# A change to a kernel

A Trainium2 kernel in raw Bass. Each change is traced through the code before it is run; then its result is given, and at the end why.

## The inputs

From the reference program:

~~~python
D_MODEL = 1024
BATCH = 1
SEQ = 256
DEPTH = 4
DEC_BATCH = 8
DEC_SEQ = 8
PAST_LEN = 1024
PAGE_SIZE = 128
N_HEADS = 16
HEAD_DIM = D_MODEL // N_HEADS
D_FF = 2816
RMS_EPS = 1e-6
ROPE_THETA = 10000.0
N_MIXERS = 4
LAYER_PATTERN = ('chunk_mlp', 'swa', 'short_conv', 'nsa')
CM_WIDTH = D_MODEL
CM_CHUNK = 128
CM_GROUPS = 4
SWA_KV_HEADS = 2
SWA_WINDOW = 128
SC_WIDTH = D_MODEL
SC_CONV_W = 3
NSA_KV_HEADS = 2
NSA_CMP_LEN = 32
NSA_CMP_STRIDE = 16
NSA_CMP_HIDDEN = 256
NSA_SEL_LEN = 64
NSA_SEL_TOP = 16
NSA_WINDOW = 128
NSA_Q_BLOCK_PROMPT = 64
NSA_Q_BLOCK_SAMPLE = 1
NEG_INF = -1e30
FORCE_SCORE = 1e9
kernel_name = 'hybrid_chunkmlp_swa_shortconv_nsa_decode_step'
_drawn_inputs = setup_inputs
def setup_inputs(seed: int = 0) -> dict:
    key = jax.random.key(seed)
    ks = iter(jax.random.split(key, 32))
    def nrm(shape, scale):
        return jax.random.normal(next(ks), shape, jnp.float32) * scale
    n_pages = PAST_LEN // PAGE_SIZE
    n_used = DEC_BATCH * n_pages
    n_pool = n_used + n_used // 4
    qd = N_HEADS * HEAD_DIM
    page_table = jax.random.permutation(next(ks), n_pool)[:n_used].reshape(DEC_BATCH, n_pages).astype(jnp.int32)
    return {
        'x_prompt': nrm((BATCH, SEQ, D_MODEL), 1.0),
        'x_sample': nrm((DEC_BATCH, DEC_SEQ, D_MODEL), 1.0),
        'cache_swa_kv': nrm((DEC_BATCH, SWA_WINDOW, 2, SWA_KV_HEADS, HEAD_DIM), 1.0),
        'state_conv': nrm((DEC_BATCH, SC_CONV_W - 1, SC_WIDTH), 1.0),
        'cache_nsa_kv': nrm((n_pool, PAGE_SIZE, 4, NSA_KV_HEADS, HEAD_DIM), 1.0),
        'cache_nsa_win_kv': nrm((DEC_BATCH, NSA_WINDOW, 2, NSA_KV_HEADS, HEAD_DIM), 1.0),
        'page_table': page_table,
        'norm_g': 1.0 + nrm((DEPTH, 3, D_MODEL), 0.05),
        'final_norm_g': 1.0 + nrm((D_MODEL,), 0.05),
        'ffn_in': nrm((DEPTH, 2, D_MODEL, 2 * D_FF), D_MODEL ** -0.5),
        'ffn_out': nrm((DEPTH, 2, D_FF, D_MODEL), D_FF ** -0.5),
        'cm_w_in': nrm((D_MODEL, 2 * CM_WIDTH), D_MODEL ** -0.5),
        'cm_norm_g': 1.0 + nrm((CM_WIDTH,), 0.05),
        'cm_w_s': nrm((CM_GROUPS, CM_CHUNK, CM_CHUNK), CM_CHUNK ** -0.5),
        'cm_b_s': 1.0 + nrm((CM_GROUPS, CM_CHUNK), 0.1),
        'cm_w_out': nrm((CM_WIDTH, D_MODEL), CM_WIDTH ** -0.5),
        'swa_w_qkv': nrm((D_MODEL, qd + 2 * SWA_KV_HEADS * HEAD_DIM), D_MODEL ** -0.5),
        'swa_sinks': nrm((N_HEADS,), 1.0),
        'swa_w_o': nrm((qd, D_MODEL), qd ** -0.5),
        'sc_w_in': nrm((D_MODEL, 3 * SC_WIDTH), D_MODEL ** -0.5),
        'sc_conv_w': nrm((SC_CONV_W, SC_WIDTH), SC_CONV_W ** -0.5),
        'sc_w_out': nrm((SC_WIDTH, D_MODEL), SC_WIDTH ** -0.5),
        'nsa_w_in': nrm((D_MODEL, qd + 6 * NSA_KV_HEADS * HEAD_DIM + 3 * N_HEADS), D_MODEL ** -0.5),
        'nsa_cmp_w1': nrm((2, NSA_CMP_LEN, HEAD_DIM, NSA_CMP_HIDDEN), (NSA_CMP_LEN * HEAD_DIM) ** -0.5),
        'nsa_cmp_pe': nrm((2, NSA_CMP_LEN, HEAD_DIM), 0.5),
        'nsa_cmp_w2': nrm((2, NSA_CMP_HIDDEN, HEAD_DIM), NSA_CMP_HIDDEN ** -0.5),
        'nsa_w_o': nrm((qd, D_MODEL), qd ** -0.5),
    }
def setup_inputs(seed=0):
    import zlib
    import numpy as np
    out = dict(_drawn_inputs(seed))
    spreads = {}
    factors = {}
    for name, (base, spread) in spreads.items():
        noise = np.random.default_rng([zlib.crc32(name.encode()), seed]).standard_normal(out[name].shape)
        drawn = base * np.exp(spread * noise) if base else spread * noise
        out[name] = jnp.asarray(drawn.astype(out[name].dtype))
    for name, factor in factors.items():
        out[name] = (out[name] * factor).astype(out[name].dtype)
    return out
~~~

## The kernel

This version passes the check below. Parts that the changes do not touch are left out, as marked.

~~~python
from contextlib import ExitStack
import numpy as np
import concourse.bass as bass
from concourse import mybir
F32 = mybir.dt.float32
F32R = mybir.dt.float32r
I32 = mybir.dt.int32
ACT = mybir.ActivationFunctionType
ALU = mybir.AluOpType
AX = mybir.AxisListType
P = 128
D = 1024
# ... lines 13 to 15 left out
T = NP_TOK + NS_TOK
NB, NQ = 8, 8
# ... lines 18 to 34 left out
def const_tables():
    c = {}
    eye = np.eye(P, dtype=np.float32)
    c["ident"] = eye
# ... lines 39 to 47 left out
    pos = np.concatenate([np.arange(NP_TOK), np.tile(PAST + np.arange(NQ), NB)]).astype(np.float32)
# ... lines 49 to 59 left out
    c["m_new"] = np.concatenate([np.where((k // NQ == b) & (k % NQ <= s), 0.0, NEG) for b in range(NB)], 1)
# ... lines 61 to 83 left out
def program(nc, A, O, schedule):
    ctx = ExitStack()
    with ctx:
# ... lines 87 to 103 left out
        x_hi = sb("x_hi", [P, KT, T], F32R)
# ... lines 105 to 122 left out
        kcmp_s = sb("kcmp_s", [P, NB, 64])
        pages = sb("page_table", [1, NB * NPAGES], I32)
        vcmp_s = sb("vcmp_s", [64, NB, P])
# ... lines 126 to 129 left out
        sc_prev = sb("sc_prev", [P, KT, 2 * NB])
# ... lines 131 to 135 left out
        bank = [ctx.enter_context(nc.psum_tensor(f"bank{i}", [P, 512], F32)) for i in range(8)]
# ... lines 137 to 158 left out
        def cst(name):
            a, n = COLS[name]
            return const[:, a:a + n]
# ... lines 162 to 172 left out
        std_ready = sem("std_ready")
# ... lines 174 to 257 left out
        def pe_norm(pe, norm):
            pe.wait_ge(ssum_step, 17 * norm + 17)
            if norm:
                pe.wait_ge(std_ready, norm)
            pe.matmul(bank[4][:, 0:T], cst("ones"), ssum[:, :], start=True, stop=True).then_inc(stat_ready, 1)
        def pe_in(pe, st):
            n0, g0, norm = st["n0"], st["g0"], st["norm"]
            def chunk(c, i=0, operand=None):
                one = n0 + c in narrow
                for half in range(1 if one else 2):
                    n, g = n0 + c, g0 + 2 * c + half
                    mm = pe_half(pe, n, half, g, x_hi, x_lo, i=i, step=2, gstep=4, operand=operand if half == 0 else None)
# ... lines 270 to 292 left out
        def act_std(act, norm):
# ... lines 294 to 296 left out
            act.activation(std[:, :], bank[4][:, 0:T], ACT.Sqrt, bias=cst("eps"), scale=1.0 / D).then_inc(std_ready, 1)
        def act_x_hi(act, norm, m):
            act.activation(x_hi[:, bass.ds(m, 1), :], x[:, bass.ds(m, 1), :], ACT.Copy,
# ... lines 300 to 333 left out
        def dve_rstd(dve, norm):
            dve.wait_ge(std_ready, norm + 1)
            dve.reciprocal(rstd[:, :], std[:, :]).then_inc(rstd_ready, 1)
            dve.wait_ge(rstd_ready, norm + 1)
        def dve_x_lo(dve, norm, m):
            dve.scalar_tensor_tensor(out=x_lo[:, bass.ds(m, 1), :], in0=x[:, bass.ds(m, 1), :],
                                     scalar=gains[:, norm, bass.ds(m, 1)], in1=x_hi[:, bass.ds(m, 1), :].bitcast(F32),
# ... lines 341 to 432 left out
        def pe_final(pe):
            pe.wait_ge(ssum_step, 17 * final_norm + 17)
            pe.wait_ge(std_ready, final_norm)
            pe.matmul(bank[4][:, 0:T], cst("ones"), ssum[:, :], start=True, stop=True).then_inc(stat_ready, 1)
# ... lines 437 to 444 left out
        for st in stages:
# ... lines 446 to 517 left out
        def act_cm_in(act, st):
# ... lines 519 to 533 left out
            for c in range(6):
# ... lines 535 to 540 left out
                if c == 4:
                    act.wait_ge(vstat_ready, 1)
                    act.activation(vstd[:, 0:2], bank[7][:, 0:2], ACT.Sqrt, bias=cst("eps"), scale=1.0 / D)
                    act.activation(vstd[0:NS_TOK, 2:3], bank[7][0:NS_TOK, 2:3], ACT.Sqrt, bias=cst("eps")[0:NS_TOK, :], scale=1.0 / D)
                    act.activation(vstd_s[:, :], bank[7][:, NS_TOK:2 * NS_TOK], ACT.Sqrt, bias=cst("eps"), scale=1.0 / D)                        .then_inc(vstd_ready, 1)
# ... lines 546 to 558 left out
        def dve_cm_in(dve, st):
            n0, g0 = st["n0"], st["g0"]
            def scales():
# ... lines 562 to 567 left out
                tri = cst("tri").rearrange("p (a j) -> p a j", a=1).broadcast_to([P, 4, P])
# ... lines 569 to 571 left out
                tri = cst("tri")[0:NS_TOK, 0:NS_TOK].rearrange("p (a j) -> p a j", a=1).broadcast_to([NS_TOK, 4, NS_TOK])
# ... lines 573 to 635 left out
        def pe_cm(pe, st):
            n0, g0, norm = st["n0"], st["g0"], st["norm"]
            def turned(m):
# ... lines 639 to 641 left out
                for c in range(3):
                    w = P if c < 2 else NS_TOK
                    t = pe.transpose(bank[5 + m % 2][0:w, P * c:P * c + P], cm_v[:, m, P * c:P * c + w], cst("ident"))
                t.then_inc(vt_turned, 1)
            def squares():
                pe.wait_ge(vsum_step, 17)
                for c in range(3):
                    w = P if c < 2 else NS_TOK
                    pe.matmul(bank[7][0:w, c:c + 1], vsum[:, P * c:P * c + w], cst("ones")[:, 0:1], start=True, stop=True)
                pe.matmul(bank[7][:, NS_TOK:2 * NS_TOK], cst("ones"), vsum[:, NP_TOK:T], start=True, stop=True).then_inc(vstat_ready, 1)
# ... lines 652 to 661 left out
            for c in range(st["chunks"]):
                for half in range(2):
                    operand = (lambda k: pe.wait_ge(xlo_ready, KT * norm + k + 1)) if c == half == 0 else None
                    pe_half(pe, n0 + c, half, g0 + 2 * c + half, x_hi, x_lo, operand=operand).then_inc(half_used, 1)
# ... lines 666 to 674 left out
        Z_COLS = 2 + NP_TOK + NB * (NQ + 2)
        if "sc" in kinds:
# ... lines 677 to 683 left out
            sc_end = area("sc_end", [P, KT, 2 + 2 * NB])
# ... lines 685 to 723 left out
                for f in range(2):
                    m, g = 2 * (c // 3) + f, g0 + 2 * c + f
                    if c % 3 and m >= 2:
                        dve.wait_ge(z_ready, m - 1)
                    dst = (sc_b[:, m:m + 1, :], sc_c[:, f:f + 1, :], sc_h[:, f:f + 1, :])[c % 3]
                    dve_take3(dve, n0 + c, f, g, dst)
                dve_split(dve, n0 + RAW + c)
                if c % 3 == 0 and c:
                    convolve(2 * (c // 3) - 2)
                    convolve(2 * (c // 3) - 1)
            convolve(KT - 2)
            convolve(KT - 1)
            dve.tensor_copy(sc_end[:, :, 0:2], sc_z[:, :, NP_TOK:NP_TOK + 2]).then_inc(sc_kept, 1)
            dve.tensor_copy(sc_end[:, :, 2:].rearrange("p m (b s) -> p m b s", s=2),
                            sc_z[:, :, 2 + NP_TOK:].rearrange("p m (b s) -> p m b s", s=NQ + 2)[:, :, :, NQ:NQ + 2])\
                .then_inc(sc_kept, 1)
        def pool_sc_in(pool, st):
            pool.wait_ge(sc_landed, 32)
            pool.memset(sc_z[:, :, 0:2], 0.0)
            pool.tensor_copy(sc_z[:, :, 2 + NP_TOK:].rearrange("p m (b s) -> p m b s", s=NQ + 2)[:, :, :, 0:2],
                             sc_prev[:, :, :].rearrange("p m (b s) -> p m b s", s=2)).then_inc(z_clear, 1)
            pool.wait_ge(z_clear, 1)
            def by_sequence(a, s=NQ):
                return a.rearrange("p (b s) -> p b s", s=s)
            def product(m):
                f = m % 2
                pool.wait_ge(evacuated, st["g0"] + 6 * (m // 2) + 5 + f)
                pool.tensor_tensor(sc_z[:, m, 2:2 + NP_TOK], sc_c[:, f, 0:NP_TOK], sc_h[:, f, 0:NP_TOK], ALU.mult)
                pool.tensor_tensor(by_sequence(sc_z[:, m, 2 + NP_TOK:], NQ + 2)[:, :, 2:NQ + 2], by_sequence(sc_c[:, f, NP_TOK:]),
                                   by_sequence(sc_h[:, f, NP_TOK:]), ALU.mult).then_inc(z_ready, 1)
            def gated(m):
                f = m % 2
                cv = sc_cv[:, f, :]
                pool.wait_ge(cv_step, 3 * m + 3)
                if m >= 2:
                    pool.wait_ge(mixer_ready, st["mixer_base"] + m - 1)
                pool.tensor_tensor(sc_y[:, f, 0:NP_TOK], sc_b[:, m, 0:NP_TOK], cv[:, 0:NP_TOK], ALU.mult)
                pool.tensor_tensor(by_sequence(sc_y[:, f, NP_TOK:]), by_sequence(sc_b[:, m, NP_TOK:]),
                                   by_sequence(cv[:, NP_TOK + 2:], NQ + 2)[:, :, 0:NQ], ALU.mult).then_inc(sc_y_ready, 1)
            def remainder(m):
                pool.wait_ge(sc_hi, m + 1)
                pool.tensor_tensor(h_lo[:, m, :], sc_y[:, m % 2, :], h_hi[:, m, :].bitcast(F32), ALU.subtract)\
                    .then_inc(mixer_ready, 1)
            for m in range(0, KT + 2, 2):
                for step, at in ((product, m), (remainder, m - 2), (gated, m)):
                    for f in range(2):
                        if 0 <= at < KT:
                            step(at + f)
        act_primed, dve_primed, pool_primed, pe_primed = [], [], [], []
        if kinds & {"swa", "nsa"}:
            rot_turned = sem("rot_turned")
            rot_sin = sem("rot_sin")
            rot_cos = sem("rot_cos")
            rope_ready = sem("rope_ready")
            rot_s, rot_c = gate_in, up
        n_rope = 0
        for st in stages:
            st["rope"] = n_rope
            n_rope += {"swa_in": 9, "nsa_in": 10}.get(st["kind"], 0)
        def flat1(a):
# ... lines 784 to 790 stand in the diff
                    pe.wait_ge(evacuated, g0 + turns[r][0] + 1)
                    pe.wait_ge(rot_sin, st["rope"] + r + 1)
                    pe.matmul(bank[5 + r % 2][:, 0:T], cst("perm"), flat1(src), start=True, stop=True).then_inc(rot_turned, 1)
            for c in range(st["chunks"]):
                one = n0 + c in narrow
                for half in range(1 if one else 2):
                    operand = (lambda k: pe.wait_ge(xlo_ready, KT * norm + k + 1)) if c == half == 0 else None
                    pe_half(pe, n0 + c, half, g0 + 2 * c + half, x_hi, x_lo, operand=operand).then_inc(half_used, 2 if one else 1)
                if c == 0:
                    pe_norm(pe, norm)
# ... lines 801 to 806 stand in the diff
            def turned(c):
                for r, _, dst in turns_of(turns, c):
                    at = st["rope"] + r
                    dve.wait_ge(rot_turned, at + 1)
                    dve.wait_ge(rope_ready, at + 1)
                    dve.tensor_tensor(rot_s[:, r % 2, :], bank[5 + r % 2][:, 0:T], cst("sin"), ALU.mult).then_inc(rot_sin, 1)
                    dve.wait_ge(rot_sin, at + 3)
                    dve.wait_ge(rot_cos, at + 1)
                    dve.tensor_tensor(flat1(dst), rot_c[:, r % 2, :], rot_s[:, r % 2, :], ALU.add).then_inc(rope_ready, 1)
            dve_rstd(dve, st["norm"])
            for c in range(st["chunks"]):
                one = n0 + c in narrow
                for half in range(1 if one else 2):
                    dve_take3(dve, n0 + c, half, g0 + 2 * c + half, outs[2 * c + half], count=2 if one else 1)
                dve_split(dve, n0 + RAW + c)
                turned(c - 1)
                if between and c in between:
                    between[c]()
            turned(st["chunks"] - 1)
        def pool_turns(pool, st, turns):
            for r, (tile, src, _) in enumerate(turns):
                at = st["rope"] + r
                pool.wait_ge(evacuated, st["g0"] + tile + 1)
                pool.wait_ge(rope_ready, at + 1)
                pool.tensor_tensor(rot_c[:, r % 2, :], flat1(src), cst("cos"), ALU.mult).then_inc(rot_cos, 1)
        def dve_take3(dve, n, half, g, dst, i=0, step=0, gstep=0, count=1):
            dve.wait_ge(half_used, 2 * n + half + 1 + 2 * step * i)
            dve.tensor_tensor(dst, bank[g % BANKS][:, 0:T].rearrange("p (a t) -> p a t", a=1),
                              rstd[:, :].rearrange("p (a t) -> p a t", a=1), ALU.mult).then_inc(evacuated, count)
        def queries(q, t, rows, grp=None):
            return q[:, bass.ds(t, 1), rows].rearrange("p a t -> p (a t)")
        def sample_rows(q, grp, b):
            return q[HD * grp:HD * grp + HD, 0:KT, bass.ds(NP_TOK + NQ * b, NQ)]
        def sample_queries(q, b):
            return q[:, 0:KT, bass.ds(NP_TOK + NQ * b, NQ)].rearrange("p (g t) s -> p g t s", g=1).broadcast_to([P, 2, KT, NQ])
        def rounds(engine, order, steps):
            def run(r, k, now=True, ahead=True):
                for *when, u, names in order:
                    if ahead if when else now:
                        for name in names.split():
                            if name in steps:
                                at = r + 1 if when else r
                                steps[name](PRIME + 3 * at + u + 1, u, at, (k + 1) % 2 if when else k)
            run(-1, 1, now=False)
            with engine.Fori(0, 3) as j:
                for k in range(2):
                    run(2 * j + k, k)
            run(6, 0)
            run(7, 1, ahead=False)
        SWA_ROUND = (
            ("next", 0, "scores mask"), ("next", 1, "scores"), (0, "turn copies"), (1, "turn"), (2, "turn"),
            ("next", 0, "negate"), (0, "values"), ("next", 2, "scores"), (1, "copies"), ("next", 1, "mask"),
            (1, "values"), ("next", 1, "negate"), (2, "copies"), ("next", 2, "mask"),
            (0, "outs"), ("next", 0, "exps"), ("next", 2, "negate"), (0, "remainder"), (1, "outs"),
            ("next", 0, "total"), ("next", 1, "exps"), ("next", 2, "exps"),
            (2, "values"), ("next", 0, "scale"), ("next", 1, "total"), ("next", 2, "total"), (2, "outs"),
            ("next", 1, "scale"), ("next", 2, "scale"), (1, "remainder"), (2, "remainder"))
        KEYS = (2 * P, 4 * P, P + NS_TOK)
        if "swa" in kinds:
            area = Area()
            at_q = area("at_q", [P, KT, T])
            at_kv = area("at_kv", [P, 2, T])
            swa_turns = [(0, at_kv[:, 0:1, :], at_kv[:, 0:1, :])]
            swa_turns += [(2 + t, at_q[:, t:t + 1, :], at_q[:, t:t + 1, :]) for t in range(KT)]
            at_vt = area("at_vt", [P, 2, P])
            at_vs = area("at_vs", [NS_TOK, P])
            at_kc = area("at_kc", [P, NB, P])
            at_vc = area("at_vc", [P, NB, P])
            at_qst = area("at_qst", [P, 3, P])
            at_vst = area("at_vst", [P, P])
            at_p = area("at_p", [P, 3, 512])
            at_pt = area("at_pt", [P, 3, 512])
            at_mx, at_neg, at_esk, at_es, at_sum, at_rec = (area("at_" + n, [P, 3, 2])
                                                            for n in ("mx", "neg", "esk", "es", "sum", "rec"))
            at_snk = area("at_snk", [P, 3, 2])
            at_none = area("at_none", [P, 1])
            at_msk = area("at_msk", [P, P + NS_TOK])
            at_sink = area("at_sink", [P, 17])
            at_sink8 = area("at_sink8", [P, 17])
            turned_bank, out_bank = [bank[5], bank[6], bank[5]], [bank[7], bank[4], bank[7]]
            swa_landed = sem("swa_landed")
            swa_passed = sem("swa_passed")
            v_turned = sem("v_turned")
            vt_ready = sem("vt_ready")
            sink_ready = sem("sink_ready")
            q_staged = sem("q_staged")
            s_ready = sem("s_ready")
            masked = sem("masked")
            at_step = [sem(f"at_step{u}") for u in range(3)]
            vst_staged = sem("vst_staged")
            neg_ready = sem("neg_ready")
            exp_ready = sem("exp_ready")
            p_ready = sem("p_ready")
            p1_ready = [sem(f"p1_ready{u}") for u in range(2)]
            pt_turned = sem("pt_turned")
            pt_copied = sem("pt_copied")
            o_ready = sem("o_ready")
            o_hi = sem("o_hi")
            o_lo = sem("o_lo")
            pool_primed += [q_staged]
            pe_primed += [s_ready, pt_turned, o_ready]
            dve_primed += [masked, neg_ready, p_ready, o_lo]
            act_primed += [exp_ready, pt_copied, o_hi]
        def groups(u):
            return at_p[:, u, 0:KEYS[u]].rearrange("p (g j) -> p g j", g=2)
        def scores_at(u, grp):
            return bank[2 * u + grp][:, 0:P * (u + 1)]
        def sp_swa_load(sp):
            sp.wait_ge(evacuated, swa_st["g0"])
            for dst, name in ((at_kc, "swa_k"), (at_vc, "swa_v")):
                sp.dma_start(dst[:, :, :], A[name]).then_inc(swa_landed, 16)
            sp.dma_start(at_sink[:, :], A["sinks"]).then_inc(swa_landed, 16)
            sp.dma_start(O["swa_passed"], A["swa_old"][:, NQ:P, :]).then_inc(swa_passed, 16)
        def sp_swa_store(sp):
            sp.wait_ge(rope_ready, 2 + swa_st["rope"] + 9)
            sp.dma_start(O["swa_kv"], at_kv[:, :, :]).then_inc(mix_stored["swa"], 16)
        def pe_swa(pe, st):
            def turn_values():
                pe.wait_ge(evacuated, st["g0"] + 2)
                for c in range(3):
# ... lines 927 to 933 stand in the diff
                pe.wait_ge(q_staged, V)
                pe.wait_ge(masked, V - (1, 3, 2)[u])
                out, q = bank[0], at_qst[:, u, :]
                if u < 2:
                    for grp in range(2):
                        rows = slice(HD * grp, HD * grp + HD)
                        mm = pe.matmul(scores_at(u, grp), at_qst[rows, u, :], at_kv[rows, 0, 0:P * (u + 1)], start=True, stop=True)
                else:
                    pe.matmul(out[:, 0:P], q, flat1(at_kc[:, bass.ds(r, 1), :]), start=True, stop=True)
                    mm = pe.matmul(out[:, P:P + NS_TOK], q, at_kv[:, 0, NP_TOK:T], start=True, stop=True)
                mm.then_inc(s_ready, 1)
            def turn(V, u, r, k):
                pe.wait_ge(p_ready, V)
                if u < 2:
                    pe.wait_ge(p1_ready[u], r + 1)
                pe.wait_ge(pt_copied, V - (1, 3, 2)[u])
                out = turned_bank[u]
                if u < 2:
                    for m in range(2 * (u + 1)):
                        tr = pe.transpose(out[:, P * m:P * m + P], at_p[:, u, P * m:P * m + P], cst("ident"))
                else:
                    pe.transpose(out[:, 0:P], at_p[:, u, 0:P], cst("ident"))
                    tr = pe.transpose(out[0:NS_TOK, P:2 * P], at_p[:, u, P:P + NS_TOK], cst("ident"))
                tr.then_inc(pt_turned, 1)
            def values(V, u, r, k):
                pe.wait_ge(pt_copied, V)
                pe.wait_ge(o_lo, V - (1, 2, 2)[u])
                out = out_bank[u][:, 0:P]
                if u < 2:
                    for c in range(u + 1):
                        for grp in range(2):
                            rows, m = slice(HD * grp, HD * grp + HD), (u + 1) * grp + c
                            mm = pe.matmul(out[rows, :], at_vt[:, c, rows], at_pt[:, u, P * m:P * m + P],
                                           start=(c == 0), stop=(c == u))
                else:
                    pe.wait_ge(vst_staged, r + 1)
                    pe.matmul(out, at_vst[:, :], at_pt[:, u, 0:P], start=True, stop=False)
                    mm = pe.matmul(out, at_vs[:, :], at_pt[0:NS_TOK, u, P:2 * P], start=False, stop=True)
                mm.then_inc(o_ready, 1)
            rounds(pe, SWA_ROUND, dict(scores=scores, turn=turn, values=values))
        def act_swa(act, st):
            act_std(act, st["norm"])
            for c in range(3):
                act_split(act, st["n0"] + RAW + c)
            act.wait_ge(v_turned, 1)
            act.activation(at_vt[:, :, :], bank[7][:, 0:2 * P].rearrange("p (c n) -> p c n", c=2), ACT.Copy).then_inc(vt_ready, 1)
            act.activation(at_vs[:, :], bank[7][0:NS_TOK, 2 * P:3 * P], ACT.Copy).then_inc(vt_ready, 1)
            for c in range(3, st["chunks"]):
                act_split(act, st["n0"] + RAW + c)
            def exps(V, u, r, k):
                act.wait_ge(neg_ready, V)
                if u < 2:
                    parts = [groups(u)[:, grp, :] for grp in range(2)]
                else:
                    parts = [at_p[:, u, 0:KEYS[u]]]
                for c, p in enumerate(parts):
                    act.activation(p, p, ACT.Exp, bias=at_neg[:, u, c:c + 1], scale=SCALE, accum_out=at_sum[:, u, c:c + 1])
                w = len(parts)
                act.wait_ge(at_step[u], 3 * r + 1)
# ... lines 993 to 1018 left out
        def dve_swa(dve, st):
            dve_in_turning(dve, st, [at_kv[:, t:t + 1, :] for t in range(2)] + [at_q[:, t:t + 1, :] for t in range(KT)], swa_turns)
# ... lines 1021 to 1025 left out
            def mask(V, u, r, k):
# ... lines 1027 to 1029 left out
                for grp in range(1 + (u < 2)):
                    if u < 2:
                        p, scored, seen = groups(u)[:, grp, :], scores_at(u, grp), cst("m_band")[:, P - P * u:2 * P]
# ... lines 1033 to 1071 left out
        def pool_swa(pool, st):
            pool.wait_ge(evacuated, st["g0"])
            pool.tensor_copy(at_msk[:, 0:P], cst("m_old"))
            pool_turns(pool, st, swa_turns)
# ... lines 1076 to 1078 left out
            def stage_queries(V, u, r, k):
# ... lines 1080 to 1085 left out
                else:
                    pool.wait_ge(masked, V - 3)
                    pool.tensor_tensor(at_qst[:, u, :].rearrange("p (g t s) -> p g t s", g=2, s=NQ), sample_queries(at_q, r),
                                       cst("bd").rearrange("p (g t s) -> p g t s", g=2, s=NQ), ALU.mult)
                    new = cst("m_new").rearrange("p (b k) -> p b k", b=NB)[:, bass.ds(r, 1), :]
# ... lines 1091 to 1100 left out
        if "nsa" in kinds:
# ... lines 1102 to 1143 left out
            nsa_turns = [(t, n_kv[:, t:t + 1, :], n_kv[:, t:t + 1, :]) for t in (2, 4)]
            nsa_turns += [(KT + t, n_q[:, t:t + 1, :], n_qr[:, t:t + 1, :]) for t in range(KT)]
# ... lines 1146 to 1149 left out
            n_sg = r2("n_sg", [P, NB, 3])
            n_vt = [xh(f"n_vt{a}", [P, 2, P]) for a in range(2)]
            n_wk = xh("n_wk", [P, NB, P])
            n_qst = xh("n_qst", [P, 2, 2, P])
            n_wv = xl("n_wv", [P, NB, P])
# ... lines 1155 to 1186 left out
            n_lay_step = sem("n_lay_step")
# ... lines 1188 to 1190 left out
            nmasked = sem("nmasked")
# ... lines 1192 to 1208 left out
            dve_primed += [nmasked, no_lo]
# ... lines 1210 to 1397 left out
            act_gelu_past(act, 6)
            act_gelu_past(act, 7)
            act_keep_past(act, 2, 1)
            act_keep_past(act, 3, 0)
            act_keep_past(act, 3, 1)
        def sp_nsa_load(sp):
            sp.dma_start(O["win_passed"], A["win_old"][:, NQ:P, :]).then_inc(win_passed, 16)
        def sp_nsa_store(sp):
            sp.wait_ge(evacuated, nsa_st["g0"] + nsa_st["groups"])
            sp.dma_start(n_wk[:, :, :], A["win_k"]).then_inc(win_landed, 16)
            sp.dma_start(n_wv[:, :, :], A["win_v"]).then_inc(win_landed, 16)
            sp.wait_ge(nhid_turned, 2)
            with sp.Fori(0, NB // 2) as i:
                for u in range(2):
                    of_round = [sp.value_load(pages[0:1, bass.ds(2 * NPAGES * i + NPAGES * u + r, 1)], min_val=0, max_val=n_pages - 1)
                                for r in range(NPAGES)]
                    sp.wait_ge(no_ready, PRIME + 3 * (u - 1) + 6 * i)
                    for r, pg in enumerate(of_round):
                        sp.dma_start(n_sel[:, u, r:r + 1, :], A["pool_sel"][bass.ds(pg, 1)].rearrange("a p n -> p a n"))\
                            .then_inc(sel_landed[u], 16)
            sp.wait_ge(rope_ready, 2 + nsa_st["rope"] + 10)
            sp.dma_start(O["nsa_kv"], n_kv[:, :, :]).then_inc(mix_stored["nsa"], 16)
        NSA_ROUND = (
            (2, "inverse"), (0, "values"), (2, "exps block_probs importance"), (0, "remainder"), (2, "block_scores"),
            (1, "turn"), (2, "block_mask"), ("next", 0, "scores"), (0, "outs"), (2, "select"),
            ("next", 0, "mask maxima"), (2, "sel_inverse"), ("next", 0, "negate"), (1, "copies values"),
            (2, "sel_exps scale"), ("next", 0, "exps"), (1, "outs"), ("next", 1, "mask"), (2, "copies"),
            (1, "remainder"), ("next", 1, "scores"), (2, "turn"), ("next", 1, "exps"), ("next", 2, "keep"),
            ("next", 1, "maxima"), ("next", 2, "scores"), ("next", 1, "negate"), ("next", 0, "inverse gate scale"),
            ("next", 2, "mask negate"), ("next", 1, "inverse"), (2, "outs"), ("next", 1, "gate scale"),
            ("next", 0, "turn copies"), (2, "remainder values"))
        def pe_nsa(pe, st):
            hid_bank = (bank[7], bank[4])
            def hidden():
                pe.wait_ge(w1_landed, 16)
                pe.wait_ge(pairs_ready, 4)
                pe.wait_ge(std_ready, st["norm"] + 1)
                for kv in range(2):
                    for pp in range(16):
                        pairs = n_pairs[:, kv, :, :].rearrange("p g n -> p (g n)")[:, pp:pp + N_STRIDE * (HROWS - 1) + 1:N_STRIDE]
                        mm = pe.matmul(hid_bank[kv][0:HROWS, 0:256], pairs, w1_new[:, kv, pp, :], start=(pp == 0), stop=(pp == 15))
                    mm.then_inc(nhid_ready, 1)
            def turn_hidden():
                for kv in range(2):
                    pe.wait_ge(nhid_copied, kv + 1)
                    for ht in range(2):
                        tr = pe.transpose(hid_bank[kv][:, 256 + 32 * ht:256 + 32 * ht + HROWS], n_hrow[:, kv, P * ht:P * ht + P],
                                          cst("ident")[0:HROWS, 0:HROWS])
                    tr.then_inc(nhid_turned, 1)
            def lay():
                pe.wait_ge(gates_ready, 1)
                pe.wait_ge(nhid_gelu, 4)
                for c in range(2):
                    pe.transpose(bank[7][:, P * c:P * c + P], n_gates[:, 0, P * c:P * c + P], cst("ident"))
                for k in range(3):
                    pe.matmul(bank[7][:, 320 + NS_TOK * k:320 + NS_TOK * (k + 1)], cst("row_of")[:, P * k:P * k + P],
                              n_gates[:, 0, NP_TOK:T], start=True, stop=True)
                for k in range(4):
                    pe.matmul(bank[7][:, 256:320], w2z[:, 0, k // 2, k % 2, :], n_hid_of(0, k), start=(k == 0), stop=(k == 3))
# ... lines 1457 to 1470 stand in the diff
                pe.wait_ge(nmasked, V - 1)
                if u < 2:
                    if u == 0:
                        pe.wait_ge(sel_kept, PRIME + r)
                    n = P * (u + 1)
                    for a in range(2):
                        for grp in range(2):
                            rows = slice(HD * grp, HD * grp + HD)
                            pe.matmul(bank[grp][:, n * a:n * a + n], n_qst[rows, u, 1, :], n_kv[rows, 2 + 2 * a, 0:n],
                                      start=True, stop=True)
                    pe.matmul(bank[2][:, 0:64], n_qst[:, u, 0, :], n_kcb[:, :], start=True, stop=True).then_inc(ns_ready, 1)
                    return
                plain, turned = n_qss[:, 0, :], n_qss[:, 1, :]
                pe.wait_ge(win_landed, 32)
                pe.matmul(bank[2][:, 0:64], turned, n_kv[:, 2, NP_TOK:T], start=True, stop=True)
                pe.matmul(bank[2][:, 64:128], turned, n_kv[:, 4, NP_TOK:T], start=True, stop=True)
                pe.matmul(bank[2][:, 128:256], turned, one(n_wk, r), start=True, stop=True)
                pe.matmul(bank[2][:, 256:256 + N_CMP_S], plain,
                          kcmp_s[:, bass.ds(r, 1), 0:N_CMP_S].rearrange("p a n -> p (a n)"), start=True, stop=True)
                pe.wait_ge(sel_landed[k], 8 * NPAGES * (r - k + 2))
                for a in range(2):
                    mm = pe.matmul(bank[a][:, :], turned, n_sel[:, k, 4 * a:4 * a + 4, 0:P], start=True, stop=True)
                mm.then_inc(ns_ready, 1)
            def importance(V, u, r, k):
# ... lines 1495 to 1501 stand in the diff
                if u < 2:
                    for a in range(2):
                        for m in range(2 * (u + 1)):
                            pe.transpose(bank[(3, 5)[a]][:, P * m:P * m + P], n_p[:, u, 512 * a + P * m:512 * a + P * m + P], ident)
                    pe.transpose(bank[6][0:64, 0:P], n_p[:, u, 1024:1088], ident).then_inc(npt_turned, 1)
                    return
                for m in range(NPAGES):
                    pe.transpose(bank[(3, 5)[m // 4]][:, P * (m % 4):P * (m % 4) + P], n_ps[:, P * m:P * m + P], ident)
                for m, (at, n) in enumerate(((1152, P), (1088, 64), (1024, 64), (1280, N_CMP_S))):
# ... lines 1511 to 1516 stand in the diff
                if u < 2:
                    pe.matmul(out, n_vcb[:, :], n_pt[0:64, 1024:1152], start=True, stop=False)
                    for a in range(2):
                        for c in range(u + 1):
                            for grp in range(2):
                                rows, m = slice(HD * grp, HD * grp + HD), (u + 1) * grp + c
                                mm = pe.matmul(out[rows, :], n_vt[a][:, c, rows], n_pt[:, 512 * a + P * m:512 * a + P * m + P],
                                               start=False, stop=(a == 1 and c == u))
                    mm.then_inc(no_ready, 1)
                    return
                pe.wait_ge(nv_staged, r + 1)
                terms = [(n_sel[:, k, m, P:2 * P], n_pts[:, P * m:P * m + P]) for m in range(NPAGES)]
                terms += [(n_vst[:, :], n_pts[:, 1024:1152]), (n_vs[1][:, :], n_pts[0:64, 1152:1280]),
                          (n_vs[0][:, :], n_pts[0:64, 1280:1408]), (n_vcst[0:N_CMP_S, :], n_pts[0:N_CMP_S, 1408:1536])]
                for m, (v, p) in enumerate(terms):
                    for grp in range(2):
                        rows = slice(HD * grp, HD * grp + HD)
                        mm = pe.matmul(out[rows, rows], v[:, rows], p[:, rows], start=(m == 0), stop=(m == len(terms) - 1))
                mm.then_inc(no_ready, 1)
            rounds(pe, NSA_ROUND, dict(scores=scores, importance=importance, turn=turn, values=values))
        def n_groups(u, a):
            return n_p[:, u, 512 * a:512 * a + 2 * P * (u + 1)].rearrange("p (g j) -> p g j", g=2)
        def n_hid_of(kv, k):
            return n_hid[:, kv, k // 2, 64 * (k % 2):64 * (k % 2) + 64]
        def one(a, t):
            return a[:, bass.ds(t, 1), :].rearrange("p a n -> p (a n)")
        def act_nsa(act, st):
            act.wait_ge(evacuated, st["g0"])
            act.dma_start(w1_new[:, :, :, :], A["cmp_w1"]).then_inc(w1_landed, 16)
            act_std(act, st["norm"])
            for c in range(4):
                act_split(act, st["n0"] + RAW + c)
            act.wait_ge(evacuated, st["g0"] + KT)
            act.activation(n_gates[:, :, :], n_gates[:, :, :], ACT.Sigmoid).then_inc(gates_ready, 1)
            hid_bank = (bank[7], bank[4])
            for kv in range(2):
                act.wait_ge(nhid_ready, kv + 1)
                act.activation(n_hrow[:, kv, :], hid_bank[kv][0:HROWS, 0:256], ACT.Copy).then_inc(nhid_copied, 1)
            act_split(act, st["n0"] + RAW + 4)
            act.wait_ge(hid_clear, 1)
            for kv in range(2):
                for ht in range(2):
                    act.wait_ge(nhid_turned, kv + 1)
                    for grp in range(2):
                        g_op = act.activation(n_hid_of(kv, 2 * ht + grp)[:, 32 * grp:32 * grp + N_CMP_P],
                                              hid_bank[kv][:, 256 + 32 * ht + 16 * grp:256 + 32 * ht + 16 * grp + N_CMP_P],
                                              ACT.Gelu_apprx_tanh, bias=cmp_bias[:, kv, ht:ht + 1])
                    g_op.then_inc(nhid_gelu, 1)
            for c in range(5, 8):
                act_split(act, st["n0"] + RAW + c)
            act.wait_ge(nv_turned, 1)
            act.wait_ge(evacuated, st["g0"] + st["groups"])
            for a in range(2):
                act.activation(n_vt[a][:, :, :], bank[5 + a][:, 0:2 * P].rearrange("p (c n) -> p c n", c=2), ACT.Copy).then_inc(nv_ready, 1)
                act.activation(n_vs[a][:, :], bank[5 + a][0:NS_TOK, 2 * P:3 * P], ACT.Copy).then_inc(nv_ready, 1)
            def exp_of(p, u, col):
                return act.activation(p, p, ACT.Exp, bias=n_neg[:, u, col:col + 1], scale=SCALE, accum_out=n_sum[:, u, col:col + 1])
            def exps(V, u, r, k):
                act.wait_ge(nneg_ready, V - PRIME)
# ... lines 1576 to 1617 left out
        def dve_nsa(dve, st):
# ... lines 1619 to 1624 left out
            def lay():
# ... lines 1626 to 1628 left out
                dve.tensor_scalar(n_gt[:, 0, 0:16], bank[7][:, 0:16], cst("any_cmp"), None, ALU.mult).then_inc(n_lay_step, 1)
                dve.tensor_copy(n_kcb[:, :], bank[7][:, 256:320]).then_inc(n_lay_step, 1)
                dve.tensor_copy(n_vcb[:, :], bank[4][0:64, 0:P]).then_inc(n_lay_step, 1)
                dve.tensor_tensor(n_srow[:, :, :], bank[7][:, 320:512].rearrange("p (k t) -> p k t", k=3),
                                  cst("tok_of").rearrange("p (k t) -> p k t", k=1).broadcast_to([P, 3, NS_TOK]), ALU.mult)\
                    .then_inc(n_lay_step, 1)
                dve.wait_ge(n_lay_step, 4)
                dve.tensor_reduce(n_sg[:, :, :], n_srow[:, :, :].rearrange("p k (b s) -> p b k s", s=NQ), AX.X, ALU.add)\
                    .then_inc(n_lay_step, 1)
            dve_in_turning(dve, st, [n_kv[:, t:t + 1, :] for t in range(6)] + [n_gates[:, :, :], None]
                           + [n_q[:, t:t + 1, :] for t in range(KT)], nsa_turns, between={1: pair_up, 6: lay})
            dve.wait_ge(evacuated, st["g0"] + st["groups"])
            dve.wait_ge(n_lay_step, 5)
# ... lines 1642 to 1644 left out
            def mask(V, u, r, k):
                dve.wait_ge(npt_turned, V - 3)
                dve.wait_ge(ns_ready, V)
                if u == 2:
                    m = cst("m_new").rearrange("p (b k) -> p b k", b=NB)[:, bass.ds(r, 1), :].broadcast_to([P, 2, NS_TOK])
                    new = n_ps[:, 1024:1152].rearrange("p (a k) -> p a k", a=2)
                    dve.tensor_tensor(new, bank[2][:, 0:128].rearrange("p (a k) -> p a k", a=2), m, ALU.add).then_inc(n_step[u], 1)
                    dve.tensor_tensor_reduce(n_ps[:, 1280:1280 + N_CMP_S], bank[2][:, 256:256 + N_CMP_S], cst("m_band")[:, 2 * P:2 * P + N_CMP_S],
# ... lines 1653 to 1657 left out
                    dve.tensor_tensor_reduce(n_ps[:, 1152:1280], bank[2][:, 128:256], cst("m_old"), 1.0, n_new[:, 1:2],
                                             ALU.add, ALU.max, n_mx[:, u, 2:3]).then_inc(nmasked, 1)
                    return
                n = P * (u + 1)
                seen = cst("m_cmp")[:, 8 - 8 * u:40 - 8 * u].rearrange("p (g n) -> p g n", g=1).broadcast_to([P, 2, 32])
                dve.tensor_tensor(n_p[:, u, 1024:1088].rearrange("p (g n) -> p g n", g=2),
                                  bank[2][:, 0:64].rearrange("p (g n) -> p g n", g=2), seen, ALU.add).then_inc(n_step[u], 1)
                for grp in range(2):
                    for a in range(2):
                        band = cst("m_band")[:, 2 * P:4 * P] if u and not a else cst("m_band")[:, P - P * u:2 * P]
                        m = dve.tensor_tensor_reduce(n_groups(u, a)[:, grp, :], bank[grp][:, n * a:n * a + n], band, 1.0, LOWEST,
                                                     ALU.add, ALU.max, n_mx[:, u, 2 * a + 2 + grp:2 * a + 3 + grp])
                m.then_inc(nmasked, 1)
# ... lines 1671 to 1675 left out
            def negate(V, u, r, k):
                dve.wait_ge(nmasked, V)
# ... lines 1678 to 1726 left out
            def block_mask(V, u, r, k):
# ... lines 1728 to 1730 left out
                dve.scalar_tensor_tensor(out=n_hit[:, 0:14], in0=n_imp[:, 0:14], scalar=n_low[:, :], in1=cst("blk_no")[:, 1:15],
# ... lines 1732 to 1735 left out
                dve.tensor_scalar(n_blk[:, :], cst("blk_no"), n_drop[:, :], NEG, ALU.is_equal, ALU.mult).then_inc(n_step[u], 1)
# ... lines 1737 to 1759 left out
        def pool_nsa(pool, st):
            pool.wait_ge(evacuated, st["g0"])
            pool.memset(n_hid[:, :, :, :], 0.0).then_inc(hid_clear, 1)
            pool_turns(pool, st, nsa_turns)
            pool.wait_ge(evacuated, st["g0"] + st["groups"])
            pool.wait_ge(rope_ready, 2 + st["rope"] + 10)
            def stage_queries(V, u, r, k):
# ... lines 1767 to 1772 left out
                for a, q in enumerate((n_q, n_qr)):
                    staged = pool.tensor_tensor(
                        n_qss[:, a, :].rearrange("p (g t s) -> p g t s", g=2, s=NQ), sample_queries(q, r),
                        cst("bd").rearrange("p (g t s) -> p g t s", g=2, s=NQ), ALU.mult)
# ... lines 1777 to 1810 left out
        def _(sp):
# ... lines 1812 to 1842 left out
        def _(pe):
# ... lines 1844 to 1852 left out
        def _(act):
# ... lines 1854 to 1874 left out
        def _(dve):
# ... lines 1876 to 1888 left out
        def _(pool):
# ... lines 1890 to 1909 left out
def lay_out(inputs, schedule):
# ... lines 1911 to 1947 left out
    for b in range(NB):
        ws_s[NQ * b:NQ * b + NQ, :, NQ * b:NQ * b + NQ] = v["cm_w_s"][:, :NQ, :NQ].transpose(2, 0, 1)
    ins["ws_s_t"] = ws_s
    bs = np.concatenate([v["cm_b_s"], v["cm_b_s"]] + [v["cm_b_s"][:, :NQ]] * NB, 1)
    ins["bs"] = np.ascontiguousarray(np.broadcast_to(bs[None], (P,) + bs.shape))
    ins["conv_w"] = np.ascontiguousarray(v["sc_conv_w"].reshape(3, KT, P).transpose(2, 0, 1))
    ins["conv_prev"] = feature_major(v["state_conv"].reshape(2 * NB, D))
    for name, cache in (("swa", v["cache_swa_kv"]), ("win", v["cache_nsa_win_kv"])):
        kv = cache.reshape(NB, P, 2, P)
        ins[name + "_k"] = np.ascontiguousarray(kv[:, :, 0].transpose(2, 0, 1))
        ins[name + "_v"] = np.ascontiguousarray(kv[:, :, 1].transpose(1, 0, 2))
        ins[name + "_old"] = np.ascontiguousarray(cache.reshape(NB, P, 2 * P))
# ... lines 1960 to 1975 left out
OUTS = {
    "y_t": (P, KT, T), "cm_v": (P, KT, NS_TOK), "conv_end": (P, KT, 2 + 2 * NB), "swa_kv": (P, 2, T),
    "swa_passed": (NB, P - NQ, 2 * P), "nsa_kv": (P, 6, T), "win_passed": (NB, P - NQ, 2 * P),
}
def assemble(got):
# ... lines 1981 to 1983 left out
    out = [y[:NP_TOK].reshape(1, NP_TOK, D), y[NP_TOK:].reshape(NB, NQ, D),
           rows(got["cm_v"]).reshape(NB, NQ, D)]
    swa = rows(got["swa_kv"])
    out.append(swa[NP_TOK - P:NP_TOK].reshape(1, P, 2, 2, HD))
    out.append(np.concatenate([got["swa_passed"], swa[NP_TOK:].reshape(NB, NQ, 2 * P)], 1).reshape(NB, P, 2, 2, HD))
    end = rows(got["conv_end"])
    out += [end[0:2].reshape(1, 2, D), end[2:].reshape(NB, 2, D)]
    nsa = rows(got["nsa_kv"])
    out += [nsa[:NP_TOK, :4 * P].reshape(1, NP_TOK, 4, 2, HD), nsa[NP_TOK:, :4 * P].reshape(NB, NQ, 4, 2, HD)]
    win = nsa[:, 4 * P:]
    out.append(win[NP_TOK - P:NP_TOK].reshape(1, P, 2, 2, HD))
    out.append(np.concatenate([got["win_passed"], win[NP_TOK:].reshape(NB, NQ, 2 * P)], 1).reshape(NB, P, 2, 2, HD))
# ... lines 1996 to 2006 left out
~~~

## The check

Each version is built for the chip and then run in the instruction-level simulator with its race detector on. The run must end, and the outputs must be finite and agree with the reference within bounds. A version can fail by a data race, a semaphore race, a deadlock, NaN or inf, wrong values, a read of memory that it has not written, or a refusal by the build. The simulator fills memory that was never written with NaN and refuses most reads of bytes that still belong to an earlier tile. The race detector takes semaphore waits and drains, with what follows from them, as order. Queue order serves between TensorE's matmuls and transposes, except in the row-tile case below; on another engine it does not order a compute instruction's write after an earlier compute instruction's read, whatever the distance. It also counts as data races, when nothing orders them, two engines on one PSUM bank and 32-partition quadrant, reads included; two matmuls from different row tiles of one tiling mode into one bank and quadrant; and two Pool instructions in which different Q7 cores both read or both write the same 16 partitions, the cores being counted from each operand's start partition. A wait on an engine's compute instruction covers its earlier compute instructions. Most reads of SBUF or PSUM bytes last written under another tensor's name are refused, padding included.

## Change 1, to the kernel above

~~~diff
--- before.py
+++ after.py
@@ -784,7 +784,10 @@
             return a.rearrange("p a n -> p (a n)")
         def turns_of(turns, c):
             return [(r, src, dst) for r, (tile, src, dst) in enumerate(turns) if tile // 2 == c]
-        def pe_in_turning(pe, st, turns, between=None):
+        def keep_clock(pe, out, count):
+            for _ in range(count):
+                pe.matmul(out[:, 0:2 * P], x_hi[:, 0, 0:P], x_hi[:, 0, 0:2 * P], start=True, stop=True)
+        def pe_in_turning(pe, st, turns, between=None, fill=None):
             n0, g0, norm = st["n0"], st["g0"], st["norm"]
             def turn(c):
                 for r, src, _ in turns_of(turns, c):
@@ -801,6 +804,8 @@
                 turn(c - 1)
                 if between and c in between:
                     between[c]()
+            if fill:
+                fill(16)
             turn(st["chunks"] - 1)
         def dve_in_turning(dve, st, outs, turns, between=None):
             n0, g0 = st["n0"], st["g0"]
@@ -927,7 +932,11 @@
                     w = P if c < 2 else NS_TOK
                     tr = pe.transpose(bank[7][0:w, P * c:P * c + P], at_kv[:, 1, P * c:P * c + w], cst("ident"))
                 tr.then_inc(v_turned, 1)
-            pe_in_turning(pe, st, swa_turns, between={1: turn_values})
+            def fill(count):
+                pe.wait_ge(std_ready, st["norm"] + 1)
+                keep_clock(pe, bank[4], count)
+            pe_in_turning(pe, st, swa_turns, between={1: turn_values}, fill=fill)
+            fill(16)
             pe.wait_ge(swa_landed, 48)
             pe.wait_ge(vt_ready, 2)
             def scores(V, u, r, k):
@@ -1457,14 +1466,18 @@
                 for k in range(4):
                     mm = pe.matmul(bank[4][0:64, 0:P], n_hid_of(1, k), w2z[:, 1, k // 2, k % 2, :], start=(k == 0), stop=(k == 3))
                 mm.then_inc(n_laid, 1)
-            pe_in_turning(pe, st, nsa_turns, between={3: hidden, 4: turn_hidden, 5: lay})
+            def fill(count):
+                pe.wait_ge(n_lay_step, 5)
+                keep_clock(pe, bank[4], count)
+            pe_in_turning(pe, st, nsa_turns, between={3: hidden, 4: turn_hidden, 5: lay}, fill=fill)
+            fill(8)
             pe.wait_ge(rot_sin, 2 + st["rope"] + 10)
             for a in range(2):
                 for c in range(3):
                     w = P if c < 2 else NS_TOK
                     tr = pe.transpose(bank[5 + a][0:w, P * c:P * c + P], n_kv[:, 3 + 2 * a, P * c:P * c + w], cst("ident"))
             tr.then_inc(nv_turned, 1)
-            pe.wait_ge(n_lay_step, 5)
+            fill(8)
             pe.wait_ge(nv_ready, 4)
             def scores(V, u, r, k):
                 pe.wait_ge(nq_staged, V)
@@ -1495,7 +1508,13 @@
                 pe.wait_ge(pc_ready, r + 1)
                 pe.matmul(bank[4][:, 0:N_CMP_S], cst("sum_r"), n_ps[:, 1280:1280 + N_CMP_S], start=True, stop=True)\
                     .then_inc(imp_ready, 1)
+            def last_fill(V, u, r, count):
+                if isinstance(r, int) and r == NB - 1:
+                    pe.wait_ge(nmasked, V + 2 - u)
+                    keep_clock(pe, bank[2], count)
             def turn(V, u, r, k):
+                if u == 2:
+                    last_fill(V, u, r, 2)
                 pe.wait_ge(np_ready[u], r + 1)
                 pe.wait_ge(npt_copied, V - 1)
                 ident = cst("ident")
@@ -1511,6 +1530,8 @@
                     tr = pe.transpose(bank[6][0:n, P * m:P * m + P], n_ps[:, at:at + n], ident)
                 tr.then_inc(npt_turned, 1)
             def values(V, u, r, k):
+                if u:
+                    last_fill(V, u, r, (0, 8, 14)[u])
                 pe.wait_ge(npt_copied, V)
                 pe.wait_ge(no_lo, V - 1)
                 out = bank[7][:, 0:P]
~~~

### Trace

1. The diff, hunk by hunk.
   - Hunk 1 adds `keep_clock`: `count` matmuls into columns 0:256 of a bank, with stationary `x_hi[:, 0, 0:P]` and moving `x_hi[:, 0, 0:2 * P]`. It has no increment. `pe_in_turning` gains `fill`.
   - Hunk 2 calls `fill(16)` before the last `turn`.
   - Hunk 3 (swa) defines `fill` as a wait on `std_ready >= norm + 1` plus matmuls into `bank[4]`, with another 16 afterwards.
   - Hunk 4 (nsa) defines `fill` as a wait on `n_lay_step >= 5` plus matmuls into `bank[4]`: 16, then 8, then 8 after `nv_turned`. The last call replaces the bare wait on 5.
   - Hunk 5 adds `last_fill` into `bank[2]`, waiting on `nmasked`, with 2 matmuls in `turn` for `u == 2`.
   - Hunk 6 adds it to `values`, with 8 for `u == 1` and 14 for `u == 2`.

2. Operand legality. Stationary is 128 x 128 and moving 128 x 256, both from the F32R tensor `x_hi`. The output is 256 fp32 = 1024 bytes, inside one 2 KiB bank. All 128 rows take part, so no row tiling arises. `start=True` clears the whole bank's bits, so no open group may stand in the bank used.

3. Is `bank[4]` still being read in swa? `act_std` reads `bank[4][:, 0:T]` and increments `std_ready`. PE waits for `norm + 1`, the increment of this norm's Sqrt. The later user is `out_bank[1]`, written by PE in `values` with its own `start`. `pe_norm` ran at `c == 0`, earlier in the PE queue. The bank side closes on that wait.

4. Is `x_hi` live in swa? The projection matmuls read it just before. The swa tiles come from `Area()`, and no printed swa line writes `x_hi`. The next norm's `act_x_hi` depends on mixer results that PE produces after both fills, so a semaphore from later PE work stands between. No fault shows in swa.

5. Can the nsa fill deadlock? There are 6 + 2 + 8 = 16 groups, so 8 chunks, 0 to 7. PE runs `lay` after chunk 5. DVE runs its own `lay` after chunk 6 and `turned(5)`, reaching `n_lay_step` 5 with four increments and the reduce. PE did `turn(5)` at c = 6 and `turn(6)` at c = 7, both before the fill. Nothing DVE needs for 5 lies behind it. No cycle.

6. Is `bank[4]` free in nsa? ACT reads hidden rows from banks 7 and 4, and PE's `lay` waits on `nhid_gelu >= 4`. DVE copies `bank[4][0:64, 0:P]` into `n_vcb` as the third increment, and count 5 follows a wait on 4. All are covered by the wait on 5. The first `importance` writes `bank[4]` later on PE.

7. `last_fill` counts. In `rounds`, `r` is an int only outside `Fori`. At `run(7, 1)` V for `u == 2` is PRIME + 24, and the wait is on V + 2 - 2 = PRIME + 24, that round's mask for u = 2. For `u == 1`, V = PRIME + 23 and the wait is on PRIME + 24. DVE issued that mask in the "next" part of run 6, so it does not wait on these PE steps. The printed `bank[2]` readers are inside `mask`, before its `nmasked` increment. No deadlock.

8. Who owns the bytes of `x_hi[:, 0, 0:256]` in nsa? Several tiles are placed with `xh` and `xl`: `n_vt = [xh(f"n_vt{a}", [P, 2, P]) ...]`, `n_wk = xh(...)`, `n_qst = xh(...)`, `n_wv = xl(...)`. The definitions of `xh` and `xl` are in left-out lines. The printed waits fit one reading, areas laid over `x_hi` and `x_lo`. SP waits for `evacuated >= g0 + groups`, the end of the projection, before DMA into `n_wk` and `n_wv`. ACT adds the same wait before writing `n_vt`, although its PSUM source needs only `nv_turned`. Pool waits likewise before staging queries. Sizes fit too: `x_hi` has 8 * 320 = 2560 elements per partition, and `n_vt` 512 + `n_wk` 1024 + `n_qst` 512 = 2048.

9. First trips of the nsa fills. Should the `xh` area start with `n_vt0`, that tile takes elements 0 to 255, exactly the moving operand. The `fill(16)` and first `fill(8)` stand before the transposes and `nv_turned`. ACT's `act.wait_ge(nv_turned, 1)` then covers these earlier PE reads. Those two fills are closed for `n_vt0`. If `n_wk` held the first bytes instead, SP's DMA would wait only for `evacuated`, which DVE raises from the last `half_used`, before the fills finish. That would already be unordered.

10. The fill after `nv_turned`. PE runs `tr.then_inc(nv_turned, 1)` and then eight matmuls reading `x_hi[:, 0, 0:256]`; its wait on `n_lay_step` was met earlier. ACT, released by `nv_turned >= 1` and `evacuated`, runs `act.activation(n_vt[a][:, :, :], bank[5 + a]...)`, writing the same bytes. PE's wait `nv_ready >= 4` stands after the fill. Does anything make ACT wait for the eight matmuls? They increment nothing, and `nv_turned` belongs to an instruction before them. The Trainium skill's architecture page says the engines run in parallel and are ordered only through semaphores. The pair is an unordered read and write. The PSUM banks, 4 against 5 and 6, do not collide; the conflict is in SBUF.

11. Later reads. `last_fill` in round 7 again names `x_hi` while the bytes hold nsa tiles. If the tiles carry their own names, that read is refused as well. It comes a whole stage later than step 10. Within step 10 the early fill matmuls read before ACT's write lands, so the unordered pair arises at that write, ahead of a read of foreign bytes.

12. Weighing. The swa fills and the bank waits hold. The overlay's exact offset is not printed, yet every plausible occupant of the first `x_hi` bytes is written in nsa after the projection. Either `n_vt0` or a DMA/Pool tile then meets a fill read with no order. The race at the post-`nv_turned` fill is forecast first; a refused read of renamed bytes is the second possibility.

Verdict before the run: it fails with a data race (chance of passing: 7 in 100).

### Result

The version read memory that it had not written, or went out of bounds.

~~~text
RuntimeError: Attempt to read data for sbuf tensor x_hi_53 (id: 10) accessed memory that's potentially conflicting with
  - n_vt0_150 (line 157, 
~~~

## Trying a fix

Step 11 named this kind of refused read, for `last_fill`; step 8 gives the overlay. `x_hi_53` (id 10) is `keep_clock`'s operand and `n_vt0_150` (line 157) the tile laid over it. The cut message does not say which nsa fill read first, so the shared helper needs operands that outlive every fill.

~~~diff
--- before.py
+++ after.py
@@ -787,5 +787,5 @@
         def keep_clock(pe, out, count):
             for _ in range(count):
-                pe.matmul(out[:, 0:2 * P], x_hi[:, 0, 0:P], x_hi[:, 0, 0:2 * P], start=True, stop=True)
+                pe.matmul(out[:, 0:2 * P], cst("ident"), cst("sin")[:, 0:2 * P], start=True, stop=True)
         def pe_in_turning(pe, st, turns, between=None, fill=None):
             n0, g0, norm = st["n0"], st["g0"], st["norm"]
~~~

No fill names `x_hi` any more, which closes both the refused read and the unordered pair of step 10. `ident` already serves PE transposes, and `sin` has T = 320 columns; PE's earlier `rot_sin` waits follow DVE reads of it. The output stays 256 columns and the counts stay. The remaining risks are the matmul's change from F32R to F32 and a left-out reader of `bank[2]` or `bank[4]`. Both seem small beside the fault removed. Chance of passing: 88 in 100.

The patched version passed the check.

The pass confirms that fills on `ident` and `sin` avoid the refused read. The patch cures the fault: no fill reads the overlaid bytes, so the unordered pair of step 10 goes too. It adds no wait and keeps every fill and count, giving up only the `x_hi` operands. "F32R to F32" rests on the left-out definition of `const`. The patched version was not run on a chip.

## Why change 1 failed

By the check's own rule most reads, these matmuls' included, may not take bytes under one tensor's name that were last written under another's. Two places break it: the fill just after `tr.then_inc(nv_turned, 1)`, which nothing orders against ACT's write, and `last_fill`, which `pe.wait_ge(nv_ready, 4)` places after that write on every schedule. The first is likely the place, with ACT's write ahead of its matmuls: had one of them read before that write, the unordered pair of step 10 would have been reported at the write, ahead of `last_fill`. Before the change, none of these nsa lines read `x_hi` after the projection.

On the chip the fill results go to `bank[4]` or `bank[2]`, and no printed line reads them before a `start=True` matmul rewrites the columns that it uses, so by the printed code stale or foreign operands reach no output. PE only reads SBUF there. The code thus points to a checker objection only.

The trace in hindsight. Step 11 had the kind of fault reported, "that read is refused as well", but only for `last_fill`, and step 12 ranked it second. Step 10 found the missing order between the fill after `nv_turned` and ACT's write; step 11 then stated without proof that "the early fill matmuls read before ACT's write lands". All of the eight may equally read after it, where the ownership refusal can fire. For `last_fill` the refusal is certain on any schedule that reaches it. Step 11 also misplaced that read as "a whole stage later": it is in round 7 of the same nsa stage. Step 12 should have left the race and the refusal at the fill after `nv_turned` unranked, as `n_vt` has its own name in `xh(f"n_vt{a}", [P, 2, P])`.

Step 12 also says that every plausible occupant of those bytes is written after the projection; that was inferred from the waits, and the message confirms only `n_vt0`.

To carry over. When added work reads a buffer that later tiles overlay under other names, check each read against the first write of those tiles to the bytes it reads. For most reads, one ordered after that write is a certain refusal, unless those bytes have since been written again under the buffer's own name. A read with no order against that write may be refused before any race is reported.
